# A change to a kernel

A Trainium2 kernel in raw Bass. Each change is traced through the code before it is run; then its result is given, and at the end why.

## The inputs

From the reference program:

~~~python
D_MODEL = 2048
BATCH = 1
SEQ = 512
DEPTH = 1
DEC_BATCH = 8
DEC_SEQ = 8
PAST_LEN = 2048
PAGE_SIZE = 128
N_HEADS = 8
QK_NOPE_DIM = 128
QK_ROPE_DIM = 64
V_HEAD_DIM = 128
Q_RANK = 512
KV_RANK = 256
MLA_WIDTH = N_HEADS * V_HEAD_DIM
MLA_SCALE = (QK_NOPE_DIM + QK_ROPE_DIM) ** -0.5
ROPE_THETA = 10000.0
Q_BLOCK = 128
POOL_GROUPS = 4
POOL_WINDOWS = (2, 4, 8, 16)
POOL_GROUP_DIM = 128
POOL_WIDTH = POOL_GROUPS * POOL_GROUP_DIM
POOL_STATE_LEN = 15
MEM_TOKENS = 256
MEM_HEADS = 4
MEM_HEAD_DIM = 128
MEM_WIDTH = MEM_HEADS * MEM_HEAD_DIM
D_MIX = MLA_WIDTH + POOL_WIDTH + MEM_WIDTH
D_IN = Q_RANK + KV_RANK + QK_ROPE_DIM + POOL_WIDTH + MEM_WIDTH + D_MIX
SPLIT_POINTS = (Q_RANK, Q_RANK + KV_RANK, Q_RANK + KV_RANK + QK_ROPE_DIM,
                Q_RANK + KV_RANK + QK_ROPE_DIM + POOL_WIDTH,
                Q_RANK + KV_RANK + QK_ROPE_DIM + POOL_WIDTH + MEM_WIDTH)
RMS_EPS = 1e-6
kernel_name = "hymba_mla_pool_memory_decode_step"
~~~

The reference program's inputs, by name, type and shape:

~~~text
x_prompt: float32 [1, 512, 2048]
x_sample: float32 [8, 8, 2048]
mem_prompt: float32 [1, 256, 2048]
cache_ckv: float32 [1, 160, 128, 256]
cache_krope: float32 [1, 160, 128, 64]
page_table: int32 [8, 16]
state_pool: float32 [1, 8, 15, 512]
cache_mem_k: float32 [1, 8, 256, 4, 128]
cache_mem_v: float32 [1, 8, 256, 4, 128]
attn_norm: float32 [1, 2048]
mem_norm: float32 [1, 2048]
w_in: float32 [1, 2048, 3904]
q_a_norm: float32 [1, 512]
w_q_b: float32 [1, 512, 8, 192]
kv_a_norm: float32 [1, 256]
w_k_b: float32 [1, 256, 8, 128]
w_v_b: float32 [1, 256, 8, 128]
w_pool: float32 [1, 4, 128, 128]
pool_scale: float32 [1, 512]
w_mem_kv: float32 [1, 2048, 1024]
w_out: float32 [1, 2048, 2048]
final_norm: float32 [2048]
~~~

## The kernel

This version passes the check below. Parts that the changes do not touch are left out, as marked.

~~~python
from contextlib import ExitStack
import numpy as np
import concourse.bass as bass
from concourse import mybir
F32 = mybir.dt.float32
F32R = mybir.dt.float32r
I32 = mybir.dt.int32
ALU = mybir.AluOpType
ACT = mybir.ActivationFunctionType
AX = mybir.AxisListType.X
P = 128
D = 2048
SEQ = 512
DB, DS = 8, 8
NS = DB * DS
# ... lines 16 to 19 left out
PAST, PAGE = 2048, 128
NPAGE = PAST // PAGE
NH, NOPE, ROPE, DV = 8, 128, 64, 128
QR, KVR = 512, 256
KV = KVR + ROPE
# ... lines 25 to 41 left out
def f32(ap):
    return ap.bitcast(F32)
# ... lines 44 to 52 left out
    def sem(self, name):
        one = self.held.enter_context(self.nc.semaphore(name))
        self.used.append(one)
        return one
# ... lines 57 to 64 left out
def memory_stage(nc, a, s):
    with ExitStack() as ctx:
        sb = lambda n, sh, dt=F32: ctx.enter_context(nc.sbuf_tensor(n, sh, dt))
        sem = s.sem
# ... lines 69 to 78 left out
        ident = sem("m_ident")
        with nc.Block() as block:
# ... lines 81 to 94 left out
            def _(pool):
                pool.memset(s.ident[:], 0.0).then_inc(ident, 1)
                pool.memset(s.ones[:], 1.0).then_inc(ident, 1)
                pool.wait_ge(ident, 2)
                pool.affine_select(out=s.ident[:], in_=s.ident[:], compare_op=ALU.not_equal, fill=1.0,
                                   base=0, pattern=[[-1, P]], channel_multiplier=1).then_inc(ident, 1)
                pool.wait_ge(ident, 3)
# ... lines 102 to 120 left out
            def _(dve):
# ... lines 122 to 127 left out
                for c in range(4):
                    dve.wait_ge(memx[c], 16)
                    dve.wait_ge(hi_done, 4 * c + 4)
                    for k in range(4 * c, 4 * c + 4):
                        dve.scalar_tensor_tensor(out=mlo[:, k, :], in0=mraw[:, k, :], scalar=s.gmem[:, k:k + 1],
                                                 in1=f32(mhi[:, k, :]), op0=ALU.mult, op1=ALU.subtract).then_inc(lo_done, 1)
# ... lines 134 to 176 left out
def split_hi(act, s, u0, u1):
    for u in range(u0, u1):
# ... lines 179 to 182 left out
        act.activation(s.whi[:, u % SPL, 0:w], s.wraw[:, u % RAW, 0:w], ACT.Copy).then_inc(s.w_hi, 1)
def split_lo(dve, s, u0, u1):
    for u in range(u0, u1):
# ... lines 186 to 189 left out
        dve.tensor_tensor(s.wlo[:, u % SPL, 0:w], s.wraw[:, u % RAW, 0:w], f32(s.whi[:, u % SPL, 0:w]),
                          ALU.subtract).then_inc(s.w_lo, 1)
# ... lines 192 to 196 left out
def projection_stage(nc, a, s):
    with ExitStack() as ctx:
        sb = lambda n, sh, dt=F32: ctx.enter_context(nc.sbuf_tensor(n, sh, dt))
        sem = s.sem
# ... lines 201 to 229 left out
        kv_z, kv_sq, kv_n, rope, prep = sem("p_kvz"), sem("p_kvsq"), sem("p_kvn"), sem("p_rope"), sem("p_prep")
# ... lines 231 to 239 left out
        with nc.Block() as block:
            @block.sync
            def _(sp):
# ... lines 243 to 253 left out
                sp.wait_ge(rope, 6)
# ... lines 255 to 269 left out
            def _(pool):
# ... lines 271 to 281 left out
                pool.tensor_tensor(t[0], k1, cos[:], ALU.mult).then_inc(rope, 1)
                pool.tensor_tensor(t[1], k2, sin[:], ALU.mult).then_inc(rope, 1)
                pool.tensor_tensor(t[2], k1, sin[:], ALU.mult).then_inc(rope, 1)
                pool.tensor_tensor(t[3], k2, cos[:], ALU.mult).then_inc(rope, 1)
                pool.wait_ge(rope, 4)
                pool.tensor_tensor(k1, t[0], t[1], ALU.subtract).then_inc(rope, 1)
                pool.tensor_tensor(k2, t[2], t[3], ALU.add).then_inc(rope, 1)
# ... lines 289 to 322 left out
            def _(act):
# ... lines 324 to 342 left out
                act.activation(wph[:], wpr[:], ACT.Copy).then_inc(wp_hi, 1)
# ... lines 344 to 355 left out
                for j in range(FEATS):
                    u = BASE + 2 * j + 2
                    split_hi(act, s, min(u, UNITS), min(u + 2, UNITS))
                    if j == 9:
                        act.wait_ge(tail, 1)
                        act.activation(xnat[0:STATE, 0, 0:GR * P], k4[0:STATE, 2, :], ACT.Copy).then_inc(tail_sb, 1)
                        act.activation(xnat[0:NS, 1, 0:GR * P], k4[0:NS, 3, :], ACT.Copy).then_inc(tail_sb, 1)
# ... lines 363 to 370 left out
            def _(dve):
# ... lines 372 to 376 left out
                for c in range(4):
                    dve.wait_ge(x_hi, 4 * c + 4)
                    for k in range(4 * c, 4 * c + 4):
                        dve.scalar_tensor_tensor(out=xlo[:, k, :], in0=s.mix[:, k, :], scalar=gx[:, k:k + 1],
                                                 in1=f32(xhi[:, k, :]), op0=ALU.mult, op1=ALU.subtract).then_inc(x_lo, 1)
# ... lines 382 to 387 left out
                dve.tensor_tensor(wpl[:], wpr[:], f32(wph[:]), ALU.subtract).then_inc(wp_lo, 1)
# ... lines 389 to 401 left out
                dve.wait_ge(rope, 6)
                for i in range(TT):
                    dve.tensor_scalar(gt[:, P * i:P * i + P], s.ident[:], rx[:, 3, i:i + 1], None, ALU.mult).then_inc(diag, 1)
# ... lines 405 to 408 left out
                for j in range(FEATS):
# ... lines 410 to 434 left out
                    if 0 <= g < GR:
# ... lines 436 to 439 left out
                        dve.scalar_tensor_tensor(out=gt[:, 0:SEQ], in0=sm[:, UPAD:UPAD + SEQ], scalar=1.0 / GW[g],
                                                 in1=U[:, g, UPAD:UPAD + SEQ], op0=ALU.mult, op1=ALU.subtract).then_inc(chain, 1)
# ... lines 442 to 448 left out
                        dve.tensor_tensor(dlo[:], gt[:, 0:T], f32(dhi[:]), ALU.subtract).then_inc(diff, 1)
# ... lines 450 to 521 left out
def query_stage(nc, a, s):
    with ExitStack() as ctx:
        sb = lambda n, sh, dt=F32: ctx.enter_context(nc.sbuf_tensor(n, sh, dt))
        sem = s.sem
        wqn, wqr = sb("wqn", [P, 4, NH * NOPE]), sb("wqr", [P, 4, NH * ROPE])
        wkt = sb("wkt", [P, NH, KVR])
# ... lines 528 to 531 left out
        qrt = sb("qr_tok", [NS, NH, 2 * ROPE])
        rt = sb("rope_tmp", [NS, 4, NH * 32])
        ps = lambda n, sh: ctx.enter_context(nc.psum_tensor(n, sh, F32))
        p_sum, p_qn, p_lat, p_rope, p_qrt, p_kt = (ps("p_sum", [P, 2, 512]), ps("p_qn", [P, 512]), ps("p_lat", [P, 2, 512]),
                                                   ps("p_rope", [NS, 512]), ps("p_qrt", [P, 512]), ps("p_kt", [P, 512]))
# ... lines 537 to 540 left out
        kt_ps, kt_sb, vs_done = sem("q_ktp"), sem("q_kts"), sem("q_vs")
# ... lines 542 to 545 left out
        with nc.Block() as block:
# ... lines 547 to 553 left out
            def _(act):
# ... lines 555 to 557 left out
                act.activation(s.vs_hi[:], s.kvn[0:NS, 4, 0:KVR], ACT.Copy).then_inc(vs_done, 1)
                act.wait_ge(lat_ps, 1)
                for c in range(2):
                    act.activation(hl(s.ql[:, :, c, :], 0), by_seq(p_lat[:, c, :]), ACT.Copy).then_inc(lat_hi, 1)
                act.wait_ge(qrt_ps, 1)
                act.activation(hl(s.qrs[:], 0), by_seq(p_qrt[:]), ACT.Copy).then_inc(qrt_hi, 1)
                act.wait_ge(qrt_hi, 1)
            @block.vector
            def _(dve):
# ... lines 567 to 581 left out
                dve.tensor_tensor(s.vs_lo[:], s.kvn[0:NS, 4, 0:KVR], f32(s.vs_hi[:]), ALU.subtract).then_inc(vs_done, 1)
                dve.wait_ge(kt_ps, 1)
                dve.tensor_copy(s.ckt_s[:], p_kt[:, 0:2 * NS]).then_inc(kt_sb, 1)
                dve.tensor_copy(s.krt_s[:], p_kt[0:ROPE, 2 * NS:3 * NS]).then_inc(kt_sb, 1)
# ... lines 586 to 590 left out
                for c in range(2):
                    dve.wait_ge(lat_hi, c + 1)
                    dve.tensor_tensor(hl(s.ql[:, :, c, :], 1), by_seq(p_lat[:, c, :]), f32(hl(s.ql[:, :, c, :], 0)),
                                      ALU.subtract).then_inc(lat_lo, 1)
                dve.wait_ge(qrt_hi, 1)
                dve.tensor_tensor(hl(s.qrs[:], 1), by_seq(p_qrt[:]), f32(hl(s.qrs[:], 0)), ALU.subtract).then_inc(qrt_lo, 1)
# ... lines 597 to 599 left out
            def _(pe):
                for c in range(2):
                    pe.transpose(p_kt[:, NS * c:NS * c + NS], s.kvn[0:NS, 4, P * c:P * c + P], s.ident[0:NS, 0:NS])
                pe.transpose(p_kt[0:ROPE, 2 * NS:3 * NS], s.kvn[0:NS, 4, KVR:KV], s.ident[0:NS, 0:NS]).then_inc(kt_ps, 1)
# ... lines 604 to 628 left out
                for h in range(NH):
                    last = pe.transpose(p_qrt[:, NS * h:NS * h + NS], qrt[:, h, :], s.ident[0:NS, 0:NS])
                last.then_inc(qrt_ps, 1)
def rope_heads(dve, link, q, cos, sin, tmp, out, heads, roped):
    q1, q2 = q[:, :, 0:32], q[:, :, 32:64]
    c, sn = over_heads(cos, heads), over_heads(sin, heads)
    link(dve.tensor_tensor(tmp[0], q1, c, ALU.mult))
    link(dve.tensor_tensor(tmp[1], q2, sn, ALU.mult))
    link(dve.tensor_tensor(tmp[2], q1, sn, ALU.mult))
    link(dve.tensor_tensor(tmp[3], q2, c, ALU.mult))
    for o in (0, ROPE):
# ... lines 640 to 652 stand in the diff
        low = sb("s_low", [NS, 2, 512])
        sc = sb("scores", [NS, 2, KEYS])
# ... lines 655 to 677 stand in the diff
                sp.dma_start(pages[:], a["page_table"]).then_inc(pg_in, 16)
                sp.dma_start(msk[:], a["new_mask"]).then_inc(misc_in, 16)
# ... lines 680 to 709 stand in the diff
                    if n + 1 < QUADS:
                        keys_hi(n + 1)
                    if n < QUADS:
                        act.wait_ge(sc_ps, n + 1)
# ... lines 714 to 725 stand in the diff
                    if q == 3 and b < DB:
                        act.wait_ge(tail_ps, b + 1)
                        act.activation(ttmp[:, 0, :], p_m[NS:2 * NS, 0:NS], ACT.Copy).then_inc(tail_low, 1)
                        act.wait_ge(nmax, b + 1)
                        act.activation(sc[:, b % 2, :], sc[:, b % 2, :], ACT.Exp, bias=st[:, b % 2, 1:2], scale=SCALE,
                                       accum_out=st[:, b % 2, 2:3]).then_inc(exped, 1)
                    if q == 0 and 2 <= b <= DB + 1:
                        act.wait_ge(pv_half, 2 * (b - 1))
                        act.activation(otmp[:], p_o[NS:2 * NS, 0:KVR], ACT.Copy).then_inc(o_low, 1)
                act.wait_ge(o_low, DB)
            @block.vector
            def _(dve):
                k = [0]
                def link(ins):
                    k[0] += 1
                    ins.then_inc(chain, 1)
                    dve.wait_ge(chain, k[0])
                def keys_lo(n):
# ... lines 744 to 752 stand in the diff
                        m = n - VRING
# ... lines 754 to 759 stand in the diff
                        keys_lo(n + 1)
                    if n < QUADS:
                        dve.wait_ge(sc_low, n + 1)
                        if q == 0 and b >= 2:
                            dve.wait_ge(pb_ps, b - 1)
# ... lines 765 to 775 stand in the diff
                        dve.tensor_tensor(pt[0:NS, 16, NS:2 * NS], p_m[0:NS, 256:256 + NS], f32(pt[0:NS, 16, 0:NS]),
# ... lines 777 to 783 stand in the diff
                                                      scalar=-3.0e38, op0=ALU.add, op1=ALU.max, accum_out=mx[:, 4:5]))
# ... lines 785 to 792 stand in the diff
                    if q == 0 and 2 <= b <= DB + 1:
                        dve.wait_ge(o_low, b - 1)
                        dve.wait_ge(inv, b - 1)
                        if b >= 3:
                            dve.wait_ge(ot_ps, b - 2)
                        link(dve.tensor_tensor(ol[:], p_o[0:NS, 0:KVR], otmp[:], ALU.add))
                        dve.tensor_scalar(ol[:], ol[:], st[:, b % 2, 3:4], None, ALU.mult).then_inc(o_sb, 1)
                        dve.wait_ge(ot_ps, b - 1)
                        for c in range(2):
                            dve.tensor_copy(olt[:, c, :, b - 2, :],
                                            p_m[:, 384 + NS * c:384 + NS * c + NS].rearrange("p (h t) -> p h t", h=NH)).then_inc(ot_sb, 1)
                dve.wait_ge(vb_ps, 1)
                mixs = s.mix[:, 0:NH, SEQ:T]
                dve.tensor_tensor(mixs, mixs, p_s[:, 0, :].rearrange("p (h t) -> p h t", h=NH), ALU.mult).then_inc(mixed, 1)
# ... lines 807 to 829 stand in the diff
                        for c in range(2):
# ... lines 831 to 850 stand in the diff
                            pe.wait_ge(o_sb, b - 1)
                        for g in range(8 * half, 8 * half + 8):
                            m = 4 * (b - 1) + g // 4
                            if g % 4 == 0:
                                pe.wait_ge(v_lo, m + 1)
                            pe.matmul(p_o[:, 0:KVR], pt[:, g, :], vh[:, m % VRING, g % 4, :], start=g == 0, stop=False)
                            last = pe.matmul(p_o[:, 0:KVR], pt[:, g, :], vl[:, m % VRING, g % 4, :], start=False, stop=False)
                        if half:
                            pe.matmul(p_o[:, 0:KVR], pt[0:NS, 16, :], s.vs_hi[:], start=False, stop=False)
                            last = pe.matmul(p_o[:, 0:KVR], pt[0:NS, 16, :], s.vs_lo[:], start=False, stop=True)
                        last.then_inc(pv_half, 1)
                    if q == 3 and b < DB:
                        if b:
                            pe.wait_ge(tail_low, b)
                            pe.wait_ge(nmax, b)
                        for c in range(2):
                            pe.matmul(p_m[:, 0:NS], f32(s.ql[:, b, c, :]), s.ckt_s[:, NS * c:NS * c + NS], start=c == 0, stop=False)
                        pe.matmul(p_m[:, 0:NS], f32(s.qrs[0:ROPE, b, :]), s.krt_s[:], start=False, stop=True).then_inc(tail_ps, 1)
                    if q == 0 and 2 <= b <= DB + 1:
                        pe.wait_ge(o_sb, b - 1)
                        if b >= 3:
                            pe.wait_ge(ot_sb, 2 * (b - 2))
                        for c in range(2):
# ... lines 874 to 880 stand in the diff
                        last = pe.matmul(p_s[:, 0, NS * h:NS * h + NS], wvb[:, c, DV * h:DV * h + DV],
                                         olt[:, c, h, :, :].rearrange("p b t -> p (b t)"), start=c == 0, stop=c == 1)
                last.then_inc(vb_ps, 1)
def prompt_operands_stage(nc, a, s):
    with ExitStack() as ctx:
        sb = lambda n, sh, dt=F32: ctx.enter_context(nc.sbuf_tensor(n, sh, dt))
        sem = s.sem
        wqr, wvb = sb("wqr_p", [P, 4, NH * ROPE]), sb("wvb_p", [P, 2, NH * DV])
        cos, sin = sb("cos_p", [P, TT, 32]), sb("sin_p", [P, TT, 32])
        ckt = sb("ckt_p", [P, 2, SEQ])
        qrt, tmp = sb("qr_tok_p", [P, 2, NH, 2 * ROPE]), sb("rope_tmp_p", [P, 4, NH * 32])
        ps = lambda n, sh: ctx.enter_context(nc.psum_tensor(n, sh, F32))
        p_ct, p_kr, p_q, p_v, p_t = ps("pp_ct", [P, 2, 512]), ps("pp_kr", [P, 512]), ps("pp_q", [P, 512]), ps("pp_v", [P, 2, 512]), ps("pp_t", [P, 2, 512])
        w_in, tab = [sem("o_w0"), sem("o_w1")], sem("o_tab")
        ct_ps, ct_sb, hi, lo = sem("o_ct"), sem("o_ctsb"), sem("o_hi"), sem("o_lo")
        v_ps, v_hi, v_lo = sem("o_vps"), sem("o_vhi"), sem("o_vlo")
        q_ps, chain, roped, t_ps, t_hi, t_lo = sem("o_qps"), sem("o_chain"), sem("o_roped"), sem("o_tps"), sem("o_thi"), sem("o_tlo")
        with nc.Block() as block:
            @block.sync
            def _(sp):
                sp.dma_start(wvb[:], a["w_vb"]).then_inc(w_in[0], 16)
# ... lines 902 to 909 left out
            def _(act):
                act.wait_ge(ct_ps, 1)
                act.activation(ckt[:], p_ct[:], ACT.Copy).then_inc(ct_sb, 1)
                act.activation(s.krst[0:ROPE, :], p_kr[0:ROPE, :], ACT.Copy).then_inc(hi, 1)
                act.wait_ge(ct_sb, 1)
                act.activation(s.cth[:], ckt[:], ACT.Copy).then_inc(hi, 1)
                for i in range(4):
                    act.activation(s.qah[:, i, :], s.zq[:, i, 0:SEQ], ACT.Copy).then_inc(hi, 1)
                    for j in range(2):
                        act.wait_ge(v_ps, 2 * i + j + 1)
                        act.activation(values_out(i, j)[0], p_v[:, j, :], ACT.Copy).then_inc(v_hi, 1)
                    act.wait_ge(t_ps, i + 1)
                    act.activation(turned(i, 0), p_t[:].rearrange("p a (h t) -> p (a h) t", t=P), ACT.Copy).then_inc(t_hi, 1)
                act.wait_ge(t_hi, 4)
            @block.vector
            def _(dve):
# ... lines 926 to 931 left out
                dve.tensor_tensor(s.krst[ROPE:2 * ROPE, :], p_kr[0:ROPE, :], f32(s.krst[0:ROPE, :]), ALU.subtract).then_inc(lo, 1)
                dve.wait_ge(hi, 2)
                dve.tensor_tensor(s.ctl[:], ckt[:], f32(s.cth[:]), ALU.subtract).then_inc(lo, 1)
                dve.wait_ge(tab, 32)
                for i in range(4):
                    dve.wait_ge(hi, 3 + i)
                    dve.tensor_tensor(s.qal[:, i, :], s.zq[:, i, 0:SEQ], f32(s.qah[:, i, :]), ALU.subtract).then_inc(lo, 1)
                    for j in range(2):
                        dve.wait_ge(v_hi, 2 * i + j + 1)
                        dve.tensor_tensor(values_out(i, j)[1], p_v[:, j, :], f32(values_out(i, j)[0]), ALU.subtract).then_inc(v_lo, 1)
# ... lines 942 to 948 left out
                    dve.tensor_tensor(turned(i, 1), p_t[:].rearrange("p a (h t) -> p (a h) t", t=P), f32(turned(i, 0)),
                                      ALU.subtract).then_inc(t_lo, 1)
                dve.wait_ge(t_lo, 4)
            @block.tensor
            def _(pe):
                for i in range(4):
                    for c in range(2):
                        pe.transpose(p_ct[:, c, P * i:P * i + P], s.kvn[:, i, P * c:P * c + P], s.ident[:])
                    last = pe.transpose(p_kr[0:ROPE, P * i:P * i + P], s.kvn[:, i, KVR:KV], s.ident[:])
# ... lines 958 to 960 left out
                for i in range(4):
# ... lines 962 to 968 left out
                    for j in range(2):
                        if i:
                            pe.wait_ge(v_lo, 2 * i - 1 + j)
                        for c in range(2):
                            last = pe.matmul(p_v[:, j, :], ckt[:, c, P * i:P * i + P], wvb[:, c, 512 * j:512 * j + 512],
# ... lines 974 to 978 left out
                    for h in range(NH):
                        last = pe.transpose(p_t[:, h // 4, P * (h % 4):P * (h % 4) + P], qrt[:, i % 2, h, :], s.ident[:])
                    last.then_inc(t_ps, 1)
TRI = [P * (i * (i + 1)) // 2 for i in range(5)]
def prompt_stage(nc, a, s):
    with ExitStack() as ctx:
        sb = lambda n, sh, dt=F32: ctx.enter_context(nc.sbuf_tensor(n, sh, dt))
        sem = s.sem
# ... lines 987 to 991 left out
        pth, ptl = sb("pt_hi", [P, 4, SEQ], F32R), sb("pt_lo", [P, 4, SEQ], F32R)
        st = sb("p_stat", [P, 2, 4, 4])
        ps = lambda n, sh: ctx.enter_context(nc.psum_tensor(n, sh, F32))
        p_qk, p_s, p_t, p_o = ps("pa_qk", [P, 2, 512]), ps("pa_s", [P, 2, 512]), ps("pa_t", [P, 2, 512]), ps("pa_o", [P, 512])
# ... lines 996 to 999 left out
        with nc.Block() as block:
# ... lines 1001 to 1024 left out
            def _(act):
                def weights(h):
# ... lines 1027 to 1029 left out
                    act.activation(wh[:, h % 2, :], wr[:, h % 2, :], ACT.Copy).then_inc(w_hi, 1)
                def queries_keys(h):
                    for j in range(2):
# ... lines 1033 to 1035 left out
                        act.activation(qkh[:, h % 2, j, :], p_qk[:, j, :], ACT.Copy).then_inc(qk_hi, 1)
# ... lines 1037 to 1039 left out
                for h in range(NH + 1):
# ... lines 1041 to 1049 left out
                    if h:
                        for j in range(4):
# ... lines 1052 to 1054 left out
                            act.activation(pth[:, j, P * j:SEQ], p_t[:, j % 2, P * j:SEQ], ACT.Copy).then_inc(t_hi, 1)
                act.wait_ge(t_hi, 4 * NH)
            @block.vector
            def _(dve):
                def weights(h):
# ... lines 1060 to 1062 left out
                    dve.tensor_tensor(wl[:, h % 2, :], wr[:, h % 2, :], f32(wh[:, h % 2, :]), ALU.subtract).then_inc(w_lo, 1)
                def queries_keys(h):
                    for j in range(2):
                        dve.wait_ge(qk_hi, 2 * h + j + 1)
                        dve.tensor_tensor(qkl[:, h % 2, j, :], p_qk[:, j, :], f32(qkh[:, h % 2, j, :]), ALU.subtract).then_inc(qk_lo, 1)
# ... lines 1068 to 1084 left out
                for h in range(NH + 1):
# ... lines 1086 to 1096 left out
                    if h:
                        for j in range(4):
                            dve.wait_ge(t_hi, 4 * (h - 1) + j + 1)
                            dve.tensor_tensor(ptl[:, j, P * j:SEQ], p_t[:, j % 2, P * j:SEQ], f32(pth[:, j, P * j:SEQ]),
                                              ALU.subtract).then_inc(t_lo, 1)
# ... lines 1102 to 1104 left out
                    if h:
                        dve.wait_ge(o_ps, h)
                        m = s.mix[:, h - 1, 0:SEQ]
                        dve.tensor_tensor(m, m, p_o[:], ALU.mult).then_inc(mixed, 1)
# ... lines 1109 to 1170 left out
def cross_stage(nc, a, s):
    with ExitStack() as ctx:
        sb = lambda n, sh, dt=F32: ctx.enter_context(nc.sbuf_tensor(n, sh, dt))
        sem = s.sem
# ... lines 1175 to 1187 left out
        ps = lambda n, sh: ctx.enter_context(nc.psum_tensor(n, sh, F32))
        p_s, p_t, p_o, p_c, p_d, p_e = (ps("pc_s", [P, 2, 512]), ps("pc_t", [P, 2, 512]), ps("pc_o", [P, 512]),
                                        ps("pc_c", [P, 512]), ps("pc_d", [P, 512]), ps("pc_e", [P, 512]))
        landed = [sem(f"c_in{i}") for i in range(3)]
# ... lines 1192 to 1207 left out
        with nc.Block() as block:
            @block.sync
            def _(sp):
                for u in range(UN):
# ... lines 1212 to 1217 left out
                    sp.dma_start(raw[:, u % 3, :], src).then_inc(landed[u % 3], 16)
# ... lines 1219 to 1229 left out
            def units(eng, u0, u1, high):
                for u in range(u0, u1):
                    if high:
                        eng.wait_ge(landed[u % 3], 16 * (u // 3 + 1))
# ... lines 1234 to 1237 left out
                    if high:
                        eng.activation(uh[:, u % 2, :], raw[:, u % 3, :], ACT.Copy).then_inc(u_hi, 1)
                    else:
                        eng.tensor_tensor(ul[:, u % 2, :], raw[:, u % 3, :], f32(uh[:, u % 2, :]), ALU.subtract).then_inc(u_lo, 1)
            @block.scalar
            def _(act):
                act.activation(vh[:], s.memkv[:, :, MW:2 * MW], ACT.Copy).then_inc(hi, 1)
                act.activation(qh[:], s.qm[:, :, 0:SEQ], ACT.Copy).then_inc(hi, 1)
                act.wait_ge(km_ps, 1)
                act.activation(kh[:], p_s[:].rearrange("p a (h m) -> p (a h) m", m=MT), ACT.Copy).then_inc(hi, 1)
                act.wait_ge(prep, 4)
                for g in range(2):
                    for h in range(MH):
                        act.activation(q_place(qp[0], g, h), q_source(g, h), ACT.Copy).then_inc(hi, 1)
                for part in PARTS:
# ... lines 1253 to 1261 left out
                    elif kind == "V":
# ... lines 1263 to 1265 left out
                        act.activation(pth[:], p_t[:], ACT.Copy).then_inc(t_hi, 1)
# ... lines 1267 to 1273 left out
                    elif kind == "D":
# ... lines 1275 to 1277 left out
                        for m in range(2):
                            act.activation(p_blocks(pp[0], m), p_e[:, P * m:P * m + P].rearrange("p (b r) -> p b r", r=32),
                                           ACT.Copy).then_inc(gt_hi, 1)
# ... lines 1281 to 1284 left out
                        act.activation(od[:], p_d[:], ACT.Copy).then_inc(gd_sb, 1)
                act.wait_ge(gd_sb, 2)
            @block.vector
            def _(dve):
# ... lines 1289 to 1294 left out
                dve.tensor_tensor(vl[:], s.memkv[:, :, MW:2 * MW], f32(vh[:]), ALU.subtract).then_inc(lo, 1)
                dve.wait_ge(hi, 2)
                dve.tensor_tensor(ql[:], s.qm[:, :, 0:SEQ], f32(qh[:]), ALU.subtract).then_inc(lo, 1)
                dve.wait_ge(hi, 3)
                dve.tensor_tensor(kl[:], p_s[:].rearrange("p a (h m) -> p (a h) m", m=MT), f32(kh[:]), ALU.subtract).then_inc(lo, 1)
                dve.wait_ge(prep, 4)
                for g in range(2):
                    for h in range(MH):
                        dve.wait_ge(hi, 4 + MH * g + h)
                        dve.tensor_tensor(q_place(qp[1], g, h), q_source(g, h), f32(q_place(qp[0], g, h)), ALU.subtract).then_inc(lo, 1)
                for part in PARTS:
                    kind, n = part[0], int(part[1])
                    if kind == "S":
# ... lines 1308 to 1310 left out
                        dve.tensor_reduce(st[:, n % 2, 0, :], p_s[:].rearrange("p a (i m) -> p (a i) m", m=MT), AX, ALU.max).then_inc(s_mx, 1)
# ... lines 1312 to 1315 left out
                    elif kind == "V":
                        dve.wait_ge(t_hi, n + 1)
                        dve.tensor_tensor(ptl[:], p_t[:], f32(pth[:]), ALU.subtract).then_inc(t_lo, 1)
                        dve.wait_ge(o_ps, n + 1)
                        m = s.mix[:, 12 + n, 0:SEQ]
                        dve.tensor_tensor(m, m, p_o[:], ALU.mult).then_inc(mixed, 1)
# ... lines 1322 to 1329 left out
                    elif kind == "D":
                        for m in range(2):
                            dve.wait_ge(gt_hi, 2 * n + 2)
                            dve.tensor_tensor(p_blocks(pp[1], m), p_e[:, P * m:P * m + P].rearrange("p (b r) -> p b r", r=32),
                                              f32(p_blocks(pp[0], m)), ALU.subtract).then_inc(gt_lo, 1)
# ... lines 1335 to 1414 left out
ORAW, OSPL = 4, 3
def output_stage(nc, a, s):
    with ExitStack() as ctx:
        sb = lambda n, sh, dt=F32: ctx.enter_context(nc.sbuf_tensor(n, sh, dt))
        sem = s.sem
# ... lines 1420 to 1428 left out
        landed = [sem(f"y_in{i}") for i in range(ORAW)]
# ... lines 1430 to 1436 left out
        with nc.Block() as block:
            @block.sync
            def _(sp):
                for u in range(OUT_UNITS):
# ... lines 1441 to 1445 left out
                    sp.dma_start(raw[:, u % ORAW, :].rearrange("p (k n) -> p k n", k=2), src).then_inc(landed[u % ORAW], 16)
# ... lines 1447 to 1459 left out
            def weights(eng, u, high):
                if high:
                    eng.wait_ge(landed[u % ORAW], 16 * (u // ORAW + 1))
# ... lines 1463 to 1466 left out
                if high:
                    eng.activation(wh[:, u % OSPL, :], raw[:, u % ORAW, :], ACT.Copy).then_inc(w_hi, 1)
                else:
                    eng.tensor_tensor(wl[:, u % OSPL, :], raw[:, u % ORAW, :], f32(wh[:, u % OSPL, :]), ALU.subtract).then_inc(w_lo, 1)
            def block_out(act, b):
# ... lines 1472 to 1474 left out
                act.activation(low[:], bank(b, 4)[NS:2 * NS, :], ACT.Copy).then_inc(lowd, 1)
# ... lines 1476 to 1482 left out
            def _(act):
                for u in range(OUT_UNITS):
                    weights(act, u, True)
                    if u < KD // 2:
                        for k in (2 * u, 2 * u + 1):
                            act.activation(mh[:, k, :], s.mix[:, k, 0:SEQ], ACT.Copy).then_inc(m_hi, 1)
                            act.activation(ms[:, k, 0:NS], s.mix[:, k, SEQ:T], ACT.Copy).then_inc(m_hi, 1)
# ... lines 1490 to 1497 left out
            def _(dve):
# ... lines 1499 to 1513 left out
                for u in range(OUT_UNITS):
                    weights(dve, u, False)
                    if u < KD // 2:
                        for kk in (2 * u, 2 * u + 1):
                            dve.wait_ge(m_hi, 2 * kk + 2)
                            dve.tensor_tensor(ml[:, kk, :], s.mix[:, kk, 0:SEQ], f32(mh[:, kk, :]), ALU.subtract).then_inc(m_lo, 1)
                            dve.tensor_tensor(ms[:, kk, NS:2 * NS], s.mix[:, kk, SEQ:T], f32(ms[:, kk, 0:NS]), ALU.subtract).then_inc(m_lo, 1)
# ... lines 1521 to 1554 left out
def build(nc, a, upto=9, debug=None):
    with ExitStack() as ctx:
        sb = lambda n, sh, dt=F32: ctx.enter_context(nc.sbuf_tensor(n, sh, dt))
        s = Shared(nc)
        sem = s.sem
        s.stored = [ctx.enter_context(nc.semaphore(f"stored_{n}")) for n in ("memory", "latents", "outputs")]
        s.mix = sb("mix", [P, KD, T])
        s.ident, s.ones = sb("ident", [P, P]), sb("ones", [P, P])
        with ExitStack() as mid:
# ... lines 1564 to 1566 left out
            s.kvn = mb("kvn", [P, TT, KV])
# ... lines 1568 to 1583 left out
            with ExitStack() as smp:
# ... lines 1585 to 1587 left out
                s.ckt_s, s.krt_s = qb("ckt_s", [P, 2 * NS]), qb("krt_s", [ROPE, NS])
                s.vs_hi, s.vs_lo = qb("vs_hi", [NS, KVR], F32R), qb("vs_lo", [NS, KVR], F32R)
# ... lines 1590 to 1596 left out
            with ExitStack() as pmt:
# ... lines 1598 to 1602 left out
                s.vh, s.vl = pb("vp_hi", [P, 4, NH * DV], F32R), pb("vp_lo", [P, 4, NH * DV], F32R)
# ... lines 1604 to 1616 left out
OUTPUTS = (("o_y_p", (1, SEQ, D)), ("o_y_s", (DB, DS, D)), ("o_ckv_p", (1, 1, SEQ, KVR)), ("o_kr_p", (1, 1, SEQ, ROPE)),
           ("o_pool_p", (1, 1, STATE, MW)), ("o_mk", (1, 1, MT, MH, MD)), ("o_mv", (1, 1, MT, MH, MD)),
           ("o_ckv_s", (1, DB, DS, KVR)), ("o_kr_s", (1, DB, DS, ROPE)), ("o_pool_s", (1, DB, STATE, MW)))
FLAT = {"o_y_p": (SEQ, D), "o_y_s": (NS, D), "o_ckv_p": (SEQ, KVR), "o_kr_p": (SEQ, ROPE), "o_pool_p": (STATE, MW),
        "o_mk": (MT, MW), "o_mv": (MT, MW), "o_ckv_s": (NS, KVR), "o_kr_s": (NS, ROPE), "o_pool_s": (DB, STATE, MW)}
def new_mask():
    m = np.full((NH, DS, DB, DB, DS), -1.0e30, np.float32)
    for b in range(DB):
        for t in range(DS):
            m[:, t, b, b, :t + 1] = 0.0
    return m.reshape(NS, DB, NS)
def causal_mask():
    m = np.zeros((P, SEQ), np.float32)
    m[:, SEQ - P:][np.triu_indices(P, 1)] = -1.0e30
    return m
def w_qk(w_q_b, w_k_b):
# ... lines 1633 to 1638 stand in the diff
    c = np.ascontiguousarray
    x = np.concatenate([x_prompt.reshape(SEQ, D), x_sample.reshape(NS, D)])
    w = w_in[0]
    col = lambda v: c(v.reshape(-1, P).T)
    w_kv = w[:, QR:QR + KV].reshape(KV_UNITS, 4, P, KV).transpose(0, 2, 1, 3).reshape(KV_UNITS, P, 4 * KV)
    o = QR + KV
    feats = [w[:, P * i:P * i + P] for i in range(4)] + [w[:, o + P * i:o + P * i + P] for i in range(8)]
    o += 2 * MW
    feats += [w[:, o + P * t:o + P * t + P] for t in GATE_TILE]
    w_feat = np.stack(feats).reshape(FEATS, 2, 8, P, P).transpose(0, 1, 3, 2, 4).reshape(2 * FEATS, P, 8 * P)
    pos = np.concatenate([np.arange(SEQ), np.tile(PAST + np.arange(DS), DB), np.zeros(TT * P - T)]).astype(np.float32)
    inv = np.float32(10000.0) ** (-np.arange(0, ROPE, 2, dtype=np.float32) / np.float32(ROPE))
    ang = (pos[:, None] * inv[None, :]).reshape(TT, P, ROPE // 2).transpose(1, 0, 2)
    count = np.stack([np.minimum(np.arange(UPAD) + 1, w_) for w_ in GW]).astype(np.float32)
    return {
        "x": x, "xT": c(x.T.reshape(KD, P, T).transpose(1, 0, 2)),
        "mem": mem_prompt.reshape(MT, D), "memT": c(mem_prompt.reshape(MT, D).T.reshape(KD, P, MT).transpose(1, 0, 2)),
        "attn_norm_c": col(attn_norm), "mem_norm_c": col(mem_norm), "q_a_norm_c": col(q_a_norm),
        "pool_scale_c": col(pool_scale), "kv_a_norm": kv_a_norm, "final_norm": final_norm.reshape(1, D),
        "w_mem_kv": w_mem_kv[0], "w_kv": c(w_kv), "w_feat": c(w_feat),
        "w_pool_t": c(w_pool[0].transpose(1, 0, 2)), "state_pool": state_pool[0],
        "state_t": c(state_pool[0].transpose(2, 0, 1).reshape(GR, P, DB * STATE).transpose(1, 0, 2).reshape(P, -1)),
        "cos_t": c(np.cos(ang)), "sin_t": c(np.sin(ang)),
        "w_qn": c(w_q_b[0][:, :, :NOPE].reshape(4, P, NH * NOPE).transpose(1, 0, 2)),
# ... lines 1663 to 1669 stand in the diff
        "mem_v": c(cache_mem_v[0].reshape(DB, 2, P, MW).transpose(0, 2, 1, 3).reshape(DB, P, 2 * MW)),
        "inv_count": c(np.broadcast_to(np.float32(1) / count, (P, GR, UPAD))),
    }
def kernel(**inputs):
    import concourse.bacc as bacc
    from concourse.bass_utils import run_bass_kernel_spmd
    arrays = laid_out(**{k: np.asarray(v) for k, v in inputs.items()})
    nc = bacc.Bacc("TRN2", target_bir_lowering=False, num_devices=1, dynamic_dma_scratch_size=1024)
    a = {n: nc.dram_tensor(f"in_{n}", v.shape, mybir.dt.from_np(v.dtype), kind="ExternalInput").ap() for n, v in arrays.items()}
    for n, _ in OUTPUTS:
# ... lines 1680 to 1682 left out
    return tuple(r.results[0][n].reshape(shape) for n, shape in OUTPUTS)
~~~

## The check

Each version is built for the chip and then run in the instruction-level simulator with its race detector on. The run must end, and the outputs must be finite and agree with the reference within bounds. A version can fail by a data race, a semaphore race, a deadlock, NaN or inf, wrong values, a read of memory that it has not written, or a refusal by the build. The simulator fills memory that was never written with NaN and refuses most reads of bytes that still belong to an earlier tile. The race detector takes semaphore waits and drains, with what follows from them, as order. Queue order serves between TensorE's matmuls and transposes, except in the row-tile case below; on another engine it does not order a compute instruction's write after an earlier compute instruction's read, whatever the distance. It also counts as data races, when nothing orders them, two engines on one PSUM bank and 32-partition quadrant, reads included; two matmuls from different row tiles of one tiling mode into one bank and quadrant; and two Pool instructions in which different Q7 cores both read or both write the same 16 partitions, the cores being counted from each operand's start partition. A wait on an engine's compute instruction covers its earlier compute instructions. Most reads of SBUF or PSUM bytes last written under another tensor's name are refused, padding included.

## Change 1, to the kernel above

~~~diff
--- before.py
+++ after.py
@@ -640,13 +640,14 @@
         dve.tensor_tensor(out[:, :, o:o + 32], tmp[0], tmp[1], ALU.subtract).then_inc(roped, 1)
         dve.tensor_tensor(out[:, :, o + 32:o + 64], tmp[2], tmp[3], ALU.add).then_inc(roped, 1)
 QUADS = DB * NPAGE // 4
+PW = 2 * KVR + PAGE
 VRING, KRING = 6, 3
 KEYS = PAST + NS
 def sample_stage(nc, a, s):
     with ExitStack() as ctx:
         sb = lambda n, sh, dt=F32: ctx.enter_context(nc.sbuf_tensor(n, sh, dt))
         sem = s.sem
-        kraw = sb("k_raw", [P, KRING, 4, KV])
+        kraw = sb("page_raw", [P, KRING, 4, PW])
         kth, ktl = sb("kt_hi", [P, 2, 2, 512], F32R), sb("kt_lo", [P, 2, 2, 512], F32R)
         kr = sb("kr_hl", [P, 2, 512], F32R)
         vh, vl = sb("v_hi", [P, VRING, 4, KVR], F32R), sb("v_lo", [P, VRING, 4, KVR], F32R)
@@ -655,23 +656,24 @@
         pt = sb("probs_t", [P, NPAGE + 1, 2 * NS], F32R)
         olt = sb("o_lat_t", [P, 2, NH, DB, DS])
         msk = sb("new_mask", [NS, DB, NS])
-        wvb = sb("wvb_s", [P, 2, NH * DV])
+        wvb = kraw[:, QUADS % KRING, :, :].rearrange("p j c -> p (j c)")[:, 0:2 * NH * DV].rearrange("p (c e) -> p c e", c=2)
         pages = sb("pages", [1, DB * NPAGE], I32)
         mx, st = sb("s_max", [NS, 5]), sb("s_stat", [NS, 2, 4])
         otmp, ol = sb("o_tmp", [NS, KVR]), sb("o_lat", [NS, KVR])
         ttmp = sb("tail_tmp", [NS, 2, NS])
         ps = lambda n, sh: ctx.enter_context(nc.psum_tensor(n, sh, F32))
-        p_k, p_r, p_s, p_m, p_p, p_o = (ps("ps_k", [P, 2, 512]), ps("ps_r", [P, 512]), ps("ps_s", [P, 2, 512]),
-                                        ps("ps_m", [P, 512]), ps("ps_p", [P, 512]), ps("ps_o", [P, 512]))
-        pg_in, misc_in = sem("s_pages"), sem("s_misc")
+        p_s, p_m, p_p, p_o = ps("ps_s", [P, 2, 512]), ps("ps_m", [P, 512]), ps("ps_p", [P, 512]), ps("ps_o", [P, 512])
+        pg_in, misc_in, vb_in = sem("s_pages"), sem("s_misc"), sem("s_vbin")
         landed = [sem(f"s_landed{i}") for i in range(KRING)]
-        kt_ps, kt_hi, kt_lo, v_hi, v_lo = sem("s_ktps"), sem("s_kthi"), sem("s_ktlo"), sem("s_vhi"), sem("s_vlo")
+        kt_hi, kt_lo, kr_lo, v_hi, v_lo = sem("s_kthi"), sem("s_ktlo"), sem("s_krlo"), sem("s_vhi"), sem("s_vlo")
         sc_ps, sc_low, sc_sb = sem("s_scps"), sem("s_sclow"), sem("s_scsb")
         tail_ps, tail_low, tail_sb, chain, exped = sem("s_tailps"), sem("s_taillow"), sem("s_tailsb"), sem("s_chain"), sem("s_exp")
         nmax, inv = sem("s_nmax"), sem("s_inv")
         pa_ps, pb_ps, pt_ps, pt_hi, pt_lo = sem("s_paps"), sem("s_pbps"), sem("s_ptps"), sem("s_pthi"), sem("s_ptlo")
         pv_half, o_low, o_sb, ot_ps, ot_sb = sem("s_pv"), sem("s_olow"), sem("s_osb"), sem("s_otps"), sem("s_otsb")
         vb_ps, mixed = sem("s_vbps"), sem("s_mixed")
+        def keys_t(n):
+            return kraw[:, n % KRING, :, KVR:2 * KVR].rearrange("p j (c k) -> p j c k", c=2)
         with nc.Block() as block:
             @block.sync
             def _(sp):
@@ -680,30 +682,39 @@
                 sp.wait_ge(pg_in, 16)
                 for n in range(QUADS):
                     if n >= KRING:
-                        sp.wait_ge(kt_ps, n - KRING + 1)
-                        sp.wait_ge(v_hi, n - KRING + 1)
+                        sp.wait_ge(kt_lo, n - KRING + 1)
+                        sp.wait_ge(kr_lo, n - KRING + 1)
                         sp.wait_ge(v_lo, n - KRING + 1)
                     for j in range(4):
                         page = sp.value_load(pages[0:1, 4 * n + j:4 * n + j + 1], min_val=0, max_val=a["cache"].shape[0] - 1)
                         sp.dma_start(kraw[:, n % KRING, j, :],
                                      a["cache"][bass.ds(page, 1), :, :].rearrange("o p c -> (o p) c")).then_inc(landed[n % KRING], 16)
-                    if n == 2:
-                        sp.dma_start(wvb[:], a["w_vb"]).then_inc(misc_in, 16)
+                sp.wait_ge(kt_lo, QUADS - KRING + 1)
+                sp.wait_ge(kr_lo, QUADS - KRING + 1)
+                sp.wait_ge(v_lo, QUADS - KRING + 1)
+                sp.dma_start(wvb, a["w_vb"]).then_inc(vb_in, 16)
             @block.gpsimd
             def _(pool):
                 for n in range(QUADS):
+                    pool.wait_ge(kt_hi, 2 * n + 1)
+                    if n:
+                        pool.wait_ge(v_lo, n)
+                    pool.tensor_tensor(kr[ROPE:P, n % 2, :].rearrange("p (j k) -> p j k", j=4), kraw[ROPE:P, n % KRING, :, 2 * KVR:PW],
+                                       f32(kr[ROPE:P, n % 2, :]).rearrange("p (j k) -> p j k", j=4), ALU.subtract).then_inc(kr_lo, 1)
                     pool.wait_ge(v_hi, n + 1)
+                    pool.wait_ge(kr_lo, n + 1)
                     pool.tensor_tensor(vl[:, n % VRING, :, :], kraw[:, n % KRING, :, 0:KVR], f32(vh[:, n % VRING, :, :]),
                                        ALU.subtract).then_inc(v_lo, 1)
                 pool.wait_ge(v_lo, QUADS)
             @block.scalar
             def _(act):
                 def keys_hi(n):
-                    act.wait_ge(kt_ps, n + 1)
+                    act.wait_ge(landed[n % KRING], 64 * (n // KRING + 1))
                     if n >= 2:
                         act.wait_ge(sc_ps, n - 1)
-                    act.activation(kth[:, n % 2, :, :], p_k[:], ACT.Copy).then_inc(kt_hi, 1)
-                    act.activation(kr[0:ROPE, n % 2, :], p_r[0:ROPE, :], ACT.Copy).then_inc(kt_hi, 1)
+                    act.activation(kr[:, n % 2, :].rearrange("p (j k) -> p j k", j=4), kraw[:, n % KRING, :, 2 * KVR:PW],
+                                   ACT.Copy).then_inc(kt_hi, 1)
+                    act.activation(kth[:, n % 2, :, :].rearrange("p c (j k) -> p j c k", j=4), keys_t(n), ACT.Copy).then_inc(kt_hi, 1)
                 keys_hi(0)
                 for n in range(QUADS + 5):
                     b, q = divmod(n, 4)
@@ -714,12 +725,12 @@
                         if n >= 2:
                             act.wait_ge(sc_sb, n - 1)
                         act.activation(low[:, n % 2, :], p_s[NS:2 * NS, n % 2, :], ACT.Copy).then_inc(sc_low, 1)
-                    if q == 1 and 1 <= b <= DB:
+                    if q == 0 and 1 <= b <= DB:
                         act.wait_ge(pa_ps, b)
                         if b >= 2:
                             act.wait_ge(pv_half, 2 * (b - 1))
                         act.activation(pt[:, 0:8, 0:NS], p_p[:].rearrange("p (g r) -> p g r", g=8), ACT.Copy).then_inc(pt_hi, 1)
-                    if q == 2 and 1 <= b <= DB:
+                    if q == 1 and 1 <= b <= DB:
                         act.wait_ge(pb_ps, b)
                         act.activation(pt[:, 8:16, 0:NS], p_p[:].rearrange("p (g r) -> p g r", g=8), ACT.Copy).then_inc(pt_hi, 1)
                         act.activation(pt[0:NS, 16, 0:NS], p_m[0:NS, 256:256 + NS], ACT.Copy).then_inc(pt_hi, 1)
@@ -744,9 +755,8 @@
                     dve.wait_ge(kt_hi, 2 * n + 2)
                     if n >= 2:
                         dve.wait_ge(sc_ps, n - 1)
-                    dve.tensor_tensor(ktl[:, n % 2, :, :], p_k[:], f32(kth[:, n % 2, :, :]), ALU.subtract).then_inc(kt_lo, 1)
-                    dve.tensor_tensor(kr[ROPE:2 * ROPE, n % 2, :], p_r[0:ROPE, :], f32(kr[0:ROPE, n % 2, :]),
-                                      ALU.subtract).then_inc(kt_lo, 1)
+                    dve.tensor_tensor(ktl[:, n % 2, :, :].rearrange("p c (j k) -> p j c k", j=4), keys_t(n),
+                                      f32(kth[:, n % 2, :, :]).rearrange("p c (j k) -> p j c k", j=4), ALU.subtract).then_inc(kt_lo, 1)
                 def values_hi(n):
                     dve.wait_ge(landed[n % KRING], 64 * (n // KRING + 1))
                     if n >= VRING:
@@ -754,6 +764,7 @@
                         dve.wait_ge(pv_half, 2 * (m // 4) + (1 if m % 4 < 2 else 2))
                     dve.tensor_copy(vh[:, n % VRING, :, :], kraw[:, n % KRING, :, 0:KVR]).then_inc(v_hi, 1)
                 keys_lo(0)
+                values_hi(0)
                 for n in range(QUADS + 5):
                     b, q = divmod(n, 4)
                     if n + 1 < QUADS:
@@ -765,11 +776,11 @@
                         dve.tensor_tensor_reduce(out=sc[:, b % 2, 512 * q:512 * q + 512], in0=p_s[0:NS, n % 2, :],
                                                  in1=low[:, n % 2, :], scale=1.0, scalar=-3.0e38, op0=ALU.add, op1=ALU.max,
                                                  accum_out=mx[:, q:q + 1]).then_inc(sc_sb, 1)
-                    if q == 1 and 1 <= b <= DB:
+                    if q == 0 and 1 <= b <= DB:
                         dve.wait_ge(pt_hi, 3 * b - 2)
                         dve.tensor_tensor(pt[:, 0:8, NS:2 * NS], p_p[:].rearrange("p (g r) -> p g r", g=8),
                                           f32(pt[:, 0:8, 0:NS]), ALU.subtract).then_inc(pt_lo, 1)
-                    if q == 2 and 1 <= b <= DB:
+                    if q == 1 and 1 <= b <= DB:
                         dve.wait_ge(pt_hi, 3 * b)
                         dve.tensor_tensor(pt[:, 8:16, NS:2 * NS], p_p[:].rearrange("p (g r) -> p g r", g=8),
                                           f32(pt[:, 8:16, 0:NS]), ALU.subtract).then_inc(pt_lo, 1)
@@ -777,7 +788,7 @@
                                           ALU.subtract).then_inc(pt_lo, 1)
                     if q == 3 and b < DB:
                         if b == 0:
-                            dve.wait_ge(misc_in, 32)
+                            dve.wait_ge(misc_in, 16)
                         dve.wait_ge(tail_low, b + 1)
                         link(dve.tensor_tensor(ttmp[:, 1, :], p_m[0:NS, 0:NS], ttmp[:, 0, :], ALU.add))
                         link(dve.tensor_tensor_reduce(out=sc[:, b % 2, PAST:KEYS], in0=ttmp[:, 1, :], in1=msk[:, b, :], scale=1.0,
@@ -785,8 +796,8 @@
                         dve.wait_ge(sc_sb, n + 1)
                         link(dve.reduce_max(st[:, b % 2, 0:1], mx[:], AX))
                         dve.tensor_scalar(st[:, b % 2, 1:2], st[:, b % 2, 0:1], -SCALE, None, ALU.mult).then_inc(nmax, 1)
-                    if n < QUADS:
-                        values_hi(n)
+                    if n + 1 < QUADS:
+                        values_hi(n + 1)
                     if q == 0 and 1 <= b <= DB:
                         dve.wait_ge(exped, b)
                         dve.reciprocal(st[:, (b - 1) % 2, 3:4], st[:, (b - 1) % 2, 2:3]).then_inc(inv, 1)
@@ -807,23 +818,12 @@
                 dve.wait_ge(mixed, 1)
             @block.tensor
             def _(pe):
-                def transpose_keys(n):
-                    pe.wait_ge(landed[n % KRING], 64 * (n // KRING + 1))
-                    if n:
-                        pe.wait_ge(kt_lo, 2 * n)
-                    for j in range(4):
-                        for c in range(2):
-                            pe.transpose(p_k[:, c, P * j:P * j + P], kraw[:, n % KRING, j, P * c:P * c + P], s.ident[:])
-                        last = pe.transpose(p_r[0:ROPE, P * j:P * j + P], kraw[:, n % KRING, j, KVR:KV], s.ident[:])
-                    last.then_inc(kt_ps, 1)
-                transpose_keys(0)
                 for n in range(QUADS + 5):
                     b, q = divmod(n, 4)
-                    if n + 1 < QUADS:
-                        transpose_keys(n + 1)
                     if n < QUADS:
                         pe.wait_ge(kt_hi, 2 * n + 2)
-                        pe.wait_ge(kt_lo, 2 * n + 2)
+                        pe.wait_ge(kr_lo, n + 1)
+                        pe.wait_ge(kt_lo, n + 1)
                         if n >= 2:
                             pe.wait_ge(sc_sb, n - 1)
                         out = p_s[:, n % 2, :]
@@ -831,20 +831,20 @@
                             pe.matmul(out, s.ql[:, b, c, :], kth[:, n % 2, c, :], start=c == 0, stop=False)
                             pe.matmul(out, s.ql[:, b, c, :], ktl[:, n % 2, c, :], start=False, stop=False)
                         pe.matmul(out, s.qrs[:, b, :], kr[:, n % 2, :], start=False, stop=True).then_inc(sc_ps, 1)
-                    if q == 1 and 1 <= b <= DB:
+                    if q == 0 and 1 <= b <= DB:
                         pe.wait_ge(exped, b)
                         if b >= 2:
                             pe.wait_ge(pt_lo, 3 * (b - 1))
                         for g in range(8):
                             last = pe.transpose(p_p[:, NS * g:NS * g + NS], sc[:, (b - 1) % 2, P * g:P * g + P], s.ident[0:NS, 0:NS])
                         last.then_inc(pa_ps, 1)
-                    if q == 2 and 1 <= b <= DB:
+                    if q == 1 and 1 <= b <= DB:
                         pe.wait_ge(pt_lo, 3 * b - 2)
                         for g in range(8):
                             pe.transpose(p_p[:, NS * g:NS * g + NS], sc[:, (b - 1) % 2, P * (8 + g):P * (9 + g)], s.ident[0:NS, 0:NS])
                         pe.transpose(p_m[0:NS, 256:256 + NS], sc[:, (b - 1) % 2, PAST:KEYS], s.ident[0:NS, 0:NS]).then_inc(pb_ps, 1)
-                    if q in (2, 3) and 1 <= b <= DB:
-                        half = q - 2
+                    if q in (1, 2) and 1 <= b <= DB:
+                        half = q - 1
                         if half:
                             pe.wait_ge(pt_lo, 3 * b)
                         elif b >= 2:
@@ -874,7 +874,7 @@
                             last = pe.transpose(p_m[:, 384 + NS * c:384 + NS * c + NS], ol[:, P * c:P * c + P], s.ident[0:NS, 0:NS])
                         last.then_inc(ot_ps, 1)
                 pe.wait_ge(ot_sb, 2 * DB)
-                pe.wait_ge(misc_in, 32)
+                pe.wait_ge(vb_in, 16)
                 pe.wait_ge(sc_sb, QUADS)
                 for h in range(NH):
                     for c in range(2):
@@ -1633,6 +1633,10 @@
     q = w_q_b[:, :, :NOPE].reshape(4, P, NH, NOPE).transpose(2, 1, 0, 3).reshape(NH, P, 4 * NOPE)
     k = w_k_b.reshape(2, P, NH, NOPE).transpose(2, 1, 0, 3).reshape(NH, P, 2 * NOPE)
     return np.concatenate([q, k], axis=-1)
+def page_rows(ckv, krope):
+    by_channel = ckv.transpose(0, 2, 1).reshape(-1, 2, P, PAGE).transpose(0, 2, 1, 3).reshape(-1, P, 2 * PAGE)
+    rope = krope.transpose(0, 2, 1)
+    return np.concatenate([ckv, by_channel, np.concatenate([rope, rope], axis=1)], axis=-1)
 def laid_out(x_prompt, x_sample, mem_prompt, cache_ckv, cache_krope, page_table, state_pool, cache_mem_k, cache_mem_v,
              attn_norm, mem_norm, w_in, q_a_norm, w_q_b, kv_a_norm, w_k_b, w_v_b, w_pool, pool_scale, w_mem_kv, w_out,
              final_norm):
@@ -1663,7 +1667,7 @@
         "w_qr": c(w_q_b[0][:, :, NOPE:].reshape(4, P, NH * ROPE).transpose(1, 0, 2)),
         "w_kbt": c(w_k_b[0].transpose(2, 1, 0)), "w_kb": c(w_k_b[0].reshape(2, P, NH * NOPE).transpose(1, 0, 2)),
         "w_vb": c(w_v_b[0].reshape(2, P, NH * DV).transpose(1, 0, 2)),
-        "cache": np.concatenate([cache_ckv[0], cache_krope[0]], axis=-1),
+        "cache": page_rows(cache_ckv[0], cache_krope[0]),
         "page_table": page_table.astype(np.int32).reshape(1, DB * NPAGE), "new_mask": new_mask(),
         "causal": causal_mask(), "w_qk": w_qk(w_q_b[0], w_k_b[0]), "w_out": w_out[0],
         "mem_kt": c(cache_mem_k[0].transpose(0, 3, 2, 1).reshape(DB, P, MH * MT)),
~~~

### Trace

1. The diff, hunk by hunk.
- `PW` = 2*256+128 = 640. `kraw` becomes `[P, 3, 4, 640]`, named `page_raw`.
- `wvb` becomes a view of kraw slot `QUADS % KRING` = 32 % 3 = 2. `p_k` and `p_r` are dropped. `vb_in` and `kr_lo` are added, `kt_ps` is removed, and `keys_t` is added.
- SP: the ring waits become `kt_lo`, `kr_lo`, `v_lo`; the wvb load moves after the loop.
- Pool: an in-place subtract on `kr[ROPE:P]`, with added waits.
- ACT: `keys_hi` reads kraw. The two probability copies move from q 1, 2 to q 0, 1.
- DVE: `keys_lo` is one instruction, `values_hi` runs one trip ahead, the probability lows move to q 0, 1, and the mask wait becomes 16.
- PE: `transpose_keys` goes. pa moves to q 0, pb to q 1, the PV halves to q 1, 2.
- Host: `page_rows` builds the 640-column cache.

2. Host layout. `by_channel` goes (n,256,128) to (n,2,128,128) to (n,128,2,128), so row p, column 256+128c+k holds ckv[k, 128c+p]. `keys_t` splits 256:512 as (c k), and kth is written as (j k) per c. Rope appears on both partition halves at 512:640. The values agree with what the transposes produced.

3. Ring and landing. A trip puts 4 DMAs of 16 on `landed[n % 3]`; `keys_hi` and `values_hi` wait for 64*(n//3+1), the full count. Reload n waits for count n-2 on all three lows, which means index n-3. Do the ACT and `values_hi` reads of that slot finish too? `kt_lo` follows `kt_hi` 2n+2, and `v_lo` follows `v_hi` n+1, so every reader is covered.

4. The wvb alias. Slot 2 last holds n = 29. SP waits for 30 on `kt_lo`, `kr_lo` and `v_lo`, so n = 0..29 are finished. 2048 floats fit in 2560, and PE reads after `pe.wait_ge(vb_in, 16)`. `misc_in` now receives only the mask, and DVE waits for 16.

5. `kr` in place. ACT writes all 128 partitions, as increment 2n+1 of `kt_hi`; Pool waits for that, then overwrites 64..127. Could ACT overwrite a slot still in use? `keys_hi` for n >= 2 waits for `sc_ps` n-1, which is scores n-2, and those waited for `kr_lo`. The operands are in SBUF, legal for Pool.

6. Pool cores. The kr operation starts at partition 64 and the vl operation at 0, so different cores touch the same partitions. `pool.wait_ge(kr_lo, n + 1)` orders one direction and `pool.wait_ge(v_lo, n)` the other.

7. Progress. DVE trip 4b+1 ends in `values_hi(4b+2)`, m = 4b-4, which needs `pv_half` 2(b-1)+1: PE half 0 in trip 4b+1. That half needs `pt_lo` 3b-2 (DVE trip 4b), `o_sb` b-1 (DVE trip 4b) and values through 4b-3, converted long before. Trip 4b+3 needs half 1 of trip 4b+2, which waits for `pt_lo` 3b from DVE trip 4b+1. No cycle appears.

8. Banks `p_p` and `p_o`. pb waits for `pt_lo` 3b-2, after both readers of pa. The next pa waits for `pt_lo` 3(b-1). Half 0 waits for `o_sb` b-1, after both readers of p_o.

9. Bank `p_m` has three users: the tail scores (columns 0:64), the new-key probabilities (256:320, partitions 0:64) and the output transposes (384:512). All are one bank; per the Trainium skill's PSUM page, a collision goes by bank and quadrant, whatever the columns, so ordering must cover all three. The output transposes run at the end of PE trip 4b, b >= 2, and DVE reads them with `dve.tensor_copy(olt[:, c, :, b - 2, :],`, incrementing `ot_sb`. The next PE writer of the bank used to be pb in trip 4b+2; now it is pb in trip 4b+1. What makes it follow those copies?

10. Take b = 2. PE trip 8 ends with the transposes and `ot_ps` = 1. PE trip 9 then waits as follows.
- `kt_hi` 20: ACT `keys_hi(9)`, start of ACT trip 8.
- `kr_lo` 10: Pool after `kt_hi` 19 and `v_lo` 9; `values_hi(8)` is in DVE trip 7.
- `kt_lo` 10: DVE `keys_lo(9)`, start of DVE trip 8.
- `sc_sb` 8: the scores of n = 7.
- `pt_lo` 3b-2 = 4: the q == 0 low part, in DVE trip 8 but ahead of the output block.

None comes after the two copies, which are the last work of DVE trip 8. The `o_sb` wait of half 0 comes after pb, and `o_sb` itself precedes the copies. The `ot_sb` wait stands only in the next output block, at b >= 3.

11. The old order: pb in trip 10 stood behind scores 10, whose `kt_lo` wait of 2*10+2 needed `keys_lo(10)`, issued in DVE trip 9 after the copies. Moving pb up one trip removes that cover. So `pe.transpose(p_m[0:NS, 256:256 + NS], ...)` writes quadrants 0 and 1 of the bank while DVE may still read all four quadrants there. Different columns do not help.

12. Remaining p_m pairs. The tail scores at q 3 follow half 1, which waited for `pt_lo` 3b, after both readers of column 256. The transposes in trip 4b follow `exped` b, hence `nmax` b and both tail readers. These stay ordered.

13. Space. kraw grows by 15360 bytes a partition and wvb gives back 8192, a net 7168. The shared allocations are partly left out, so no total can be formed. PSUM shrinks by three banks.

14. Weighing. Steps 2 to 8 and 12 close. Steps 9 to 11 leave a PE write and a DVE read of one PSUM bank and quadrant with no path between them, first at b = 2 and again for each later b. It needs no rare timing for a detector that works on order. SBUF space is the lesser risk. The forecast is a data race on `p_m`.

Verdict before the run: it fails with a data race (chance of passing: 6 in 100).

### Result

The version failed with a data race.

~~~text
PsumBankConflict: PSUM bank conflict (core 0): DVE READ(ps_m) and the earlier PE WRITE(ps_m) both use PSUM bank 2, partitions 0-31, and nothing orders them: the earlier instruction is PE instruction #3354 and engine DVE is only synchronized with PE instructions through #3340.
Prior Instruction I-7891 :  PE Matmult out=[dt.float32@ps_m_set+256:[[512, 64], [1, 64]]] in=[dt.float32@ident_set:[[128, 64], [1, 64]], dt.float32@scores_set+4160:[[4224, 64], [1, 64]]] start_tensor_calc=True stop_tensor_calc=True is_transpose=True tile_size=(64, 64) tile_position=(0, 0)  update:S[s_pbps]++1
Current Instruction I-7363 : DVE TensorCopy wait:S[s_otps]>=1 out=[dt.float32@o_lat_t_set:[[1024, 128], [64, 8], [1, 8]]] in=[dt.float32@ps_m_set+384:[[512, 128], [1, 64]]]  update:S[s_otsb]++1
  Fi
~~~

## Trying a fix

Steps 9 to 11 found this. I-7891 is the pb transpose to `ps_m_set+256`; I-7363 is the DVE copy from `ps_m_set+384` under `s_otps` >= 1, b = 2. DVE knows PE only through #3340, not #3354. pb must wait for both copies: `ot_sb` 2(b-1).

~~~diff
--- before.py
+++ after.py
@@ -841,4 +841,6 @@
                     if q == 1 and 1 <= b <= DB:
                         pe.wait_ge(pt_lo, 3 * b - 2)
+                        if b >= 2:
+                            pe.wait_ge(ot_sb, 2 * (b - 1))
                         for g in range(8):
                             pe.transpose(p_p[:, NS * g:NS * g + NS], sc[:, (b - 1) % 2, P * (8 + g):P * (9 + g)], s.ident[0:NS, 0:NS])
~~~

Two copies per output block bring `ot_sb` to 2(b-1) at the end of DVE trip 4b, so pb of trip 4b+1 now follows both. The copies need only `ot_ps` b-1 and earlier PE work, all issued before pb, so no cycle forms; at b = 8 the count is 14. ACT's read of the new pb columns is ordered too. The chief risk is a fault in the page layout, the `wvb` alias or the `kr` handoff that the early stop hid; the printed waits cover the alias and the handoff, and step 2 traced the layout. Chance of passing: 89 in 100.

The patched version passed the check.

The run confirms that the added wait closes the conflict, and the check found no second fault behind it; the patched version was not run on a chip. It cures the fault and keeps every part of the change. The wait also holds the eight `p_p` transposes, which never touch the bank. In "pb must wait for both copies", "must" is too strong: another bank would also do.

## Why change 1 failed

The rule that decides, from the message and the Trainium skill's PSUM page, is bank by quadrant, whatever the columns. Before the change pb in trip 4b+2 was covered by its own wait for `pt_lo` 3b-2: DVE made that increment in trip 4b+1, after the copies of trip 4b. The `kt_lo` wait of the scores gave a second cover, except at b = 8, where trip 34 has no scores. The change moves the low part to DVE trip 4b, ahead of the copies, and pb to trip 4b+1, so both covers go. A chip would be harmed: where the two accesses overlap in time, that page says the reader mostly gets wrong data and the run ends with status 1004.

The trace in hindsight. The forecast was right, and steps 9 to 11 decided it.

Step 10 is false in "stands only in the next output block": `pe.wait_ge(ot_sb, 2 * DB)` also stands after the loop. It does not order pb.

Step 11 names only the `kt_lo` cover of the old order. It misses the `pt_lo` wait of pb itself, which covered every b and was lost because the DVE low part moved ahead of the copies.

Step 14's "again for each later b" holds for b = 3 to 8; the block at b = 9 has copies but no pb.

Step 13 left the SBUF total open on left-out lines. The patched version allocates the same tensors and passed, so they fit. That pass also bears out step 7's finding of no cycle, now with one wait more.

To carry over. When a PSUM write, or the work that its waits count, moves to another trip, list every access by another engine to any column of that bank and quadrant, and find what orders the write against each one. A wait that still stands may count work that now comes ahead of the access it used to cover.
